# A change to a kernel

A Trainium2 kernel in raw Bass for eight cores. Each change is traced through the code before it is run; then its result is given, and at the end why.

## The inputs

From the reference program:

~~~python
D_MODEL = 1024
BATCH = 1
SEQ = 256
DEPTH = 4
DEC_BATCH = 1
DEC_SEQ = 512
PAST_LEN = 128
N_MIXERS = 3
N_A = (DEPTH + 2) // 3
N_B = (DEPTH + 1) // 3
N_C = DEPTH // 3
W_TOK = D_MODEL
N_MEM = 256
MEM_HEADS = 4
MEM_HEAD_DIM = 64
W_MEM = MEM_HEADS * MEM_HEAD_DIM
W_BRANCH = W_TOK + W_MEM
CONV_WIDTH = 31
RWKV_HEAD = 64
RWKV_HEADS = W_TOK // RWKV_HEAD
RANK_W = 64
RANK_A = 64
P_B = 3 * W_TOK + RANK_W + RANK_A
NA_HEAD_DIM = 64
NA_HEADS = W_TOK // NA_HEAD_DIM
GRID_W = 64
WIN_R = 8
WIN_C = 16
IN_A = 2 * W_TOK + W_MEM + W_BRANCH
IN_B = P_B + W_MEM + W_BRANCH
IN_C = 3 * W_TOK + W_MEM + W_BRANCH
RMS_EPS = 1e-6
LN_EPS = 1e-5
GN_EPS = 64e-5
DECAY_SCALE = math.exp(-0.5)
NEG_INF = -1e30
kernel_name = "hybrid_conv_rwkv7_natten_encoder"
_drawn_inputs = setup_inputs
def setup_inputs(seed: int = 0) -> dict:
    key = jax.random.key(seed)
    ks = jax.random.split(key, 32)
    f32 = jnp.float32
    def nrm(k, shape, scale):
        return jax.random.normal(k, shape, f32) * scale
    D = D_MODEL
    return {
        "x_prompt": nrm(ks[0], (BATCH, SEQ, D), 1.0),
        "x_sample": nrm(ks[1], (DEC_BATCH, DEC_SEQ, D), 1.0),
        "mem_prompt": nrm(ks[2], (BATCH, N_MEM, D), 1.0),
        "mem_sample": nrm(ks[3], (DEC_BATCH, N_MEM, D), 1.0),
        "pre_norm": 1.0 + nrm(ks[4], (DEPTH, D), 0.02),
        "post_norm": 1.0 + nrm(ks[5], (DEPTH, D), 0.02),
        "mem_norm": 1.0 + nrm(ks[6], (DEPTH, D), 0.02),
        "w_mem_kv": nrm(ks[7], (DEPTH, D, 2 * W_MEM), D ** -0.5),
        "a_w_in": nrm(ks[8], (N_A, D, IN_A), D ** -0.5),
        "a_conv_w": nrm(ks[9], (N_A, CONV_WIDTH, W_TOK), CONV_WIDTH ** -0.5),
        "a_conv_b": nrm(ks[10], (N_A, W_TOK), 0.02),
        "a_ln_g": 1.0 + nrm(ks[11], (N_A, W_TOK), 0.02),
        "a_ln_b": nrm(ks[12], (N_A, W_TOK), 0.02),
        "a_w_out": nrm(ks[13], (N_A, W_BRANCH, D), W_BRANCH ** -0.5),
        "b_w_in": nrm(ks[14], (N_B, D, IN_B), D ** -0.5),
        "b_mu": jax.random.uniform(ks[15], (N_B, 2, P_B), f32),
        "b_w0": nrm(ks[16], (N_B, 2, W_TOK), 0.5),
        "b_w_up": nrm(ks[17], (N_B, 2, RANK_W, W_TOK), 0.5 * RANK_W ** -0.5),
        "b_a0": nrm(ks[18], (N_B, 2, W_TOK), 0.3),
        "b_a_up": nrm(ks[19], (N_B, 2, RANK_A, W_TOK), 0.5 * RANK_A ** -0.5),
        "b_k_k": 0.85 + nrm(ks[20], (N_B, W_TOK), 0.05),
        "b_k_a": 1.0 + nrm(ks[21], (N_B, W_TOK), 0.05),
        "b_r_k": nrm(ks[22], (N_B, RWKV_HEADS, RWKV_HEAD), 0.1),
        "b_ln_g": 1.0 + nrm(ks[23], (N_B, W_TOK), 0.02),
        "b_ln_b": nrm(ks[24], (N_B, W_TOK), 0.02),
        "b_w_out": nrm(ks[25], (N_B, W_BRANCH, D), W_BRANCH ** -0.5),
        "c_w_in": nrm(ks[26], (N_C, D, IN_C), D ** -0.5),
        "c_rpb": nrm(ks[27], (N_C, NA_HEADS, 2 * WIN_R - 1, 2 * WIN_C - 1), 0.1),
        "c_w_out": nrm(ks[28], (N_C, W_BRANCH, D), W_BRANCH ** -0.5),
    }
def setup_inputs(seed=0):
    import zlib
    import numpy as np
    out = dict(_drawn_inputs(seed))
    spreads = {}
    factors = {'mem_norm': 8.0,
     'b_k_k': 21.907,
     'b_ln_g': 3.752,
     'b_ln_b': 7.703,
     'a_ln_g': 3.343,
     'a_ln_b': 4.075,
     'c_rpb': 8.0}
    for name, (base, spread) in spreads.items():
        noise = np.random.default_rng([zlib.crc32(name.encode()), seed]).standard_normal(out[name].shape)
        drawn = base * np.exp(spread * noise) if base else spread * noise
        out[name] = __import__('jax').numpy.asarray(drawn.astype(out[name].dtype))
    for name, factor in factors.items():
        out[name] = (out[name] * factor).astype(out[name].dtype)
    return out
~~~

## The kernel

This version passes the check below. Parts that the changes do not touch are left out, as marked.

~~~python
import math
from contextlib import ExitStack
import concourse.bass as bass
import numpy as np
from concourse import mybir
F32 = mybir.dt.float32
F32R = mybir.dt.float32r
ACT = mybir.ActivationFunctionType
ALU = mybir.AluOpType
AX_X = mybir.AxisListType.X
P = 128
D = 1024
KD = D // P
KB = (D + 256) // P
PART_LAYERS = (1, 2)
PART, REST = KD, KB - KD
N = 512
MEM = 256
# ... lines 19 to 28 left out
L = LOCAL_OUT + 2 * HALO
WINDOWS = max(GROUP_CORES)
QT = L // 2
KINDS = (0, 1, 2, 0)
LAYERS = len(KINDS)
WIDTH = (N, N, L, L)
ROWS = (P, P, QT, QT)
MEM_UNITS = [2 * w // r for w, r in zip(WIDTH, ROWS)]
MEM_FIRST = [sum(MEM_UNITS[:l]) for l in range(LAYERS + 1)]
RMS_EPS, LN_EPS, GN_EPS = 1e-6, 1e-5, 64e-5
DECAY = math.exp(-0.5)
HEAD_SCALE = 64 ** -0.5
C = 64
# ... lines 42 to 45 left out
BPAR = 15
MU, W0, A0, KG, KA, RK, LNG, LNB = 0, 6, 8, 10, 11, 12, 13, 14
APAR = TAPS + 3
NEG = -1e30
RING = 4
AV_AT = 384
def share(total, parts):
    return [total * (n + 1) // parts - total * n // parts for n in range(parts)]
GATES_AHEAD = (5, 0, 2, 4)
# ... lines 55 to 76 stand in the diff
    steps = (8 - GATES_AHEAD[l] - GATES_WITHIN[l] - GATES_BEHIND[l] + 4 * (l == 0)) * KD - FIRST_GAP[l]
    first, *others = share(steps, 2 * u)
# ... lines 79 to 87 stand in the diff
def takes(g):
    out = {"S0": pe_plan(g - 1).get("M3", "").count("p") if g else 0}
    for at, steps in pe_plan(g).items():
        if at in TAKEN_IN:
# ... lines 92 to 99 left out
    for l, kind in enumerate(KINDS):
# ... lines 101 to 119 left out
class Serial:
    def __init__(self, eng):
        self.eng, self.count = eng, {}
    def go(self, sem, ins):
        ins.then_inc(sem, 1)
        self.count[sem.name] = self.count.get(sem.name, 0) + 1
    def do(self, sem, ins):
        self.go(sem, ins)
        self.settle(sem)
    def settle(self, sem):
        self.eng.wait_ge(sem, self.count[sem.name])
def trunk_kernel(nc, x, mem, w_mem, w_a, w_b, w_c, w_out, gains, a_par, b_par, lora_up, bias,
# ... lines 132 to 136 left out
    with ctx:
        def sem(name):
            return ctx.enter_context(nc.semaphore(name))
        def sb(name, *shape, stack=ctx, dtype=F32):
            return stack.enter_context(nc.sbuf_tensor(name, [P, *shape], dtype))
        ps = ctx.enter_context(nc.psum_tensor("ps", [P, 8, 512], F32))
        xn = sb("xn", KD, N)
        ring = sb("ring", RING, KB * P)
        br = sb("br", KB, N)
# ... lines 146 to 151 stand in the diff
        sq = sb("sq", 2, N, stack=region)
        rstd = sb("rstd", N, stack=region)
        memr = sb("memr", KD, MEM, stack=region)
        memn = sb("memn", KD, MEM, stack=region)
# ... lines 156 to 160 left out
        z_out = sb("z_out", KD, N, stack=region)
# ... lines 162 to 207 left out
        xk, sg, cum, dd, kk, ysum, bon, g_tmp = (sb(n, N, stack=wkv) for n in
            ("xk", "sg", "cum", "dd", "kk", "ysum", "bon", "g_tmp"))
        tmp = sg
# ... lines 211 to 219 left out
        spill = nc.dram_tensor("spill", (P, KD, N), F32, kind="Internal").ap()
        const_in, y_out, x_spilled, x_back = (sem(n) for n in ("const_in", "y_out", "x_spilled", "x_back"))
        mem_in, x_in = ([sem(f"{n}{s}") for s in range(QUARTERS)] for n in ("mem_in", "x_in"))
        apar_in, bpar_in, up_in, bias_in, mask_in, keep_in = (sem(n) for n in
# ... lines 224 to 231 stand in the diff
        bm_ready, mem_scaled, mem_back, kv_back = (sem(n) for n in ("bm_ready", "mem_scaled", "mem_back", "kv_back"))
# ... lines 233 to 252 stand in the diff
        def conv_bank(i):
            return 3 if i % 2 == 0 else 7
        taps_before = [8 * sum(t[1] for t in CONV_TAPS[:la]) for la in range(2)]
        adds_before = [8 * sum(t[1] - 1 for t in CONV_TAPS[:la]) for la in range(2)]
        conv_ps_before = [8 * sum(t[2] > 0 for t in CONV_TAPS[:la]) for la in range(2)]
# ... lines 258 to 263 stand in the diff
            return 2 * l + 2
        def branch(k):
# ... lines 266 to 279 left out
        def _(sp):
            quarter = [slice(KD // QUARTERS * n, KD // QUARTERS * (n + 1)) for n in range(QUARTERS)]
            for n, blocks in enumerate(quarter):
                sp.dma_start(memr[:, blocks, :], mem[:, blocks, :]).then_inc(mem_in[n], 16)
                if n == 0:
                    sp.dma_start(square[:, :, :], square_c).then_inc(const_in, 16)
                    sp.dma_start(gain[:, :], gains).then_inc(const_in, 16)
# ... lines 287 to 355 left out
        def _(pe):
# ... lines 357 to 417 left out
            def part_steps(l, done):
                w = WIDTH[l]
                for i in range(8):
                    n = num[l, "part", i, 0]
                    for k in range(PART):
# ... lines 423 to 429 left out
                        if k == PART - 1:
                            ins.then_inc(cols_done, 1)
                        yield
            def rest_tile(l, i):
# ... lines 434 to 439 left out
                for k in range(REST):
                    at = (t * REST + k) * P
# ... lines 442 to 457 stand in the diff
                for i in range(2, 4):
# ... lines 459 to 461 left out
                    for c in range(2):
                        for k in range(KD):
                            ins = mm(ps[:, n % 2, c * P:(c + 1) * P], memn[:, k, c * P:(c + 1) * P],
                                     ring[:, n % RING, k * P:(k + 1) * P], start=k == 0, stop=k == KD - 1)
                            if k == KD - 1 and c == 1:
                                ins.then_inc(cols_done, 1)
# ... lines 468 to 472 left out
            def attention_units(a, first, n, rows, s_mm, turned, v_ready, v_of, fill, gaps):
# ... lines 474 to 479 left out
                for u in range(n):
# ... lines 481 to 490 left out
                    ins.then_inc(tp_done[a], 1)
# ... lines 492 to 496 left out
                    for h in range(2):
                        for c in range(chunks):
                            at = (h * chunks + c) * rows
                            ins = mm(ps[64 * h:64 * h + 64, 5, AV_AT:AV_AT + rows], v_of(u, h, c),
                                     probs_t[:, at:at + rows], start=c == 0, stop=c == chunks - 1)
# ... lines 502 to 508 stand in the diff
                src = x_of(l)[1]
                if kind == 2:
                    for p in range(2):
                        project(l, "pairs", p, 1, xn, N, None if p else (normed, in_norm(l)))
                        values(l, p)
                    pe.wait_ge(picked, 2 * (WINDOWS + 1))
                for i in range(4):
                    project(l, "q", i, 0, src, w, None if i or kind == 2 else (normed, in_norm(l)))
                if kind == 0:
                    la = l // 3
                    def taps(i):
# ... lines 520 to 522 left out
                        pe.wait_ge(glu_done, 9 * la + i + 2)
                        pe.wait_ge(diag_done, diag_before[la] + (i + 1) * pe_taps)
                        if i >= 2:
                            pe.wait_ge(conv_done, 8 * la + i - 1)
# ... lines 527 to 530 left out
                        ins.then_inc(conv_ps, 1)
# ... lines 532 to 546 left out
                if kind == 0:
                    pe.wait_ge(conv_done, 8 * (la + 1))
                    for k in range(KD):
                        ins = mm(ps[:, 2, 0:w], ones, z_out[:, k, 0:w], start=k == 0, stop=k == KD - 1)
                    ins.then_inc(mean_done, 1)
# ... lines 552 to 558 stand in the diff
                    pe.wait_ge(kv_back, 16)
                mk, mv = memory_of(l)
                tiles = w // rows
                def mem_scores(u):
                    hp, t = u // tiles, u % tiles
                    for h in range(2):
                        r = slice(64 * h, 64 * h + 64)
                        ins = mm(ps[0:rows, score_bank(u) + h, 0:MEM], mq[r, hp, t * rows:(t + 1) * rows], mk[r, hp, :],
# ... lines 567 to 595 left out
                    pe.wait_ge(gated[1], 32)
                elif kind == 1:
# ... lines 598 to 611 stand in the diff
                            yield
                            pe.wait_ge(up_act, q * 4 + 2 * d + 2)
                            pe.wait_ge(bon_in, q * 2 + d + 1)
# ... lines 615 to 628 stand in the diff
                        def heads(out, lhs, rhs_, **kw):
                            for h in range(2):
                                r = slice(64 * h, 64 * h + 64)
                                ins = mm(out[r], lhs[r], rhs_[r], **kw)
                            return ins
                        def each(b, d, lhs, rhs_, sem_):
                            for c in range(QUAD):
                                ins = heads(ps[:, bank(d, b), c * C:(c + 1) * C], lhs[:, d, c, :], rhs_[:, d, c, :],
                                            start=True, stop=True)
                            ins.then_inc(sem_, 1)
# ... lines 639 to 644 left out
                        def pairs(b, d, rows):
# ... lines 646 to 648 left out
                            ins.then_inc(q_pairs, 1)
                        def turn(b, at, d, rows):
                            for c in range(QUAD):
                                for h in range(2):
                                    r = slice(64 * h, 64 * h + 64)
                                    ins = mm(ps[r, bank(d, b), at + c * C:at + (c + 1) * C], tokens(rows, d, c)[r], ident[r, r],
                                             start=True, stop=True)
                            return ins
                        pe.wait_ge(prepared, (p + 1) * PREPARED)
                        for d in range(2):
                            if g:
# ... lines 660 to 668 stand in the diff
                        for d in range(2):
                            if g:
# ... lines 671 to 698 left out
                        for m in range(QUAD):
# ... lines 700 to 723 left out
                            for d in range(2):
# ... lines 725 to 728 left out
                                heads(out, bt[:, d, c, :], unew[:, d, c, :], start=False, stop=True).then_inc(c_s, 1)
# ... lines 730 to 739 left out
                    def later_pairs():
                        for p in range(2, 8):
                            yield from pair_steps(p)
# ... lines 743 to 749 stand in the diff
                        return gap
                    for _ in pair_steps(0):
# ... lines 752 to 756 left out
                    projection = later_pairs()
                    for p in range(8):
                        prepared_ = prepare(p + 1) if p < 7 else iter(())
                        normed_ = group_norm(p - 1) if p else iter(())
# ... lines 761 to 767 left out
                    pe.wait_ge(g_done, 8 * GN_DONE)
# ... lines 769 to 771 left out
                for i in range(8):
                    (rest_tile if l in PART_LAYERS else out_tile)(l, i)
                    if i >= 2:
# ... lines 775 to 785 stand in the diff
            f = nc.scalar.activation
            def take(l, name, i, s, dst, func, **kw):
# ... lines 788 to 790 left out
            def square(q, k, src, w):
                if 8 * q + k >= 2:
                    act.wait_ge(sq_used, 8 * q + k - 1)
                a_.go(sq_ready, f(sq[:, k % 2, 0:w], src[:, k, 0:w], ACT.Square))
            def squares(q, src, w, ready):
                for k in range(KD):
# ... lines 797 to 804 stand in the diff
                    return lambda: take(l, "mem", i, 0, mk[:, i, :], ACT.Copy)
                def values():
# ... lines 807 to 822 left out
            def attention_units(a, first, n, rows, src, turned, after, gaps):
                keys = 512 if a else 256
                def exp(u):
                    act.wait_ge(sc_max[a], first + u + 1)
                    for h in range(2):
                        a_.do(ex_done[a], f(exps[0:rows, u % 2, h * keys:(h + 1) * keys], src(u, h), ACT.Exp,
                                            bias=stat[0:rows, u % 2, h:h + 1], accum_out=stat[0:rows, u % 2, 2 + h:3 + h]))
                exp(0)
                for u in range(n):
# ... lines 832 to 838 left out
                        act.wait_ge(av_done[a], first + u)
# ... lines 840 to 845 stand in the diff
            mean_root(in_norm(0), N)
            memory(0)
            for l in range(LAYERS):
                kind, w, rows = KINDS[l], WIDTH[l], ROWS[l]
# ... lines 850 to 863 left out
                if kind == 0:
                    la = l // 3
                    first_tap, count, pe_taps = CONV_TAPS[la]
                    act.wait_ge(apar_in, 16 * (la + 1))
                    def tap_products(i, which):
                        act.wait_ge(glu_done, 9 * la + i + 2)
# ... lines 870 to 876 left out
                    for i in range(8):
# ... lines 878 to 882 left out
                        act.wait_ge(glu_done, 9 * la + i + 1)
# ... lines 884 to 902 left out
                if kind == 0:
                    for k in range(KD):
                        act.wait_ge(centred, 8 * la + k + 1)
                        if k >= 2:
# ... lines 907 to 914 stand in the diff
                        a_.do(l_silu, f(z_out[:, k, 0:w], z_out[:, k, 0:w], ACT.Silu, scale=apar[:, b + 1:b + 2],
                                        bias=apar[:, b + 2:b + 3]))
                attention_units(0, MEM_FIRST[l], MEM_UNITS[l], rows,
# ... lines 918 to 927 left out
                elif kind == 1:
# ... lines 929 to 936 left out
                    def prepare(q):
                        now = q % 2
                        for d in range(2):
                            if d or q:
                                act.wait_ge(kk_done, q * 2 + d)
# ... lines 942 to 948 left out
                            act.wait_ge(kk_raw, q * 2 + d + 1)
                            a_.go(kk_sq, f(tmp[:, :], kk[:, :], ACT.Square))
                            a_.go(decays, f(dd[:, :], cum[:, :], ACT.Exp, scale=-DECAY))
# ... lines 952 to 966 stand in the diff
                        def flat(buf, d):
# ... lines 968 to 1061 left out
        def _(pool):
# ... lines 1063 to 1073 left out
            for l in range(LAYERS):
# ... lines 1075 to 1100 left out
                elif KINDS[l] == 1:
# ... lines 1102 to 1111 left out
                    def prepare(q):
                        now = q % 2
                        def par(c):
                            return bpar[:, q * BPAR + c:q * BPAR + c + 1]
                        for d in range(2):
# ... lines 1117 to 1120 left out
                            if d or q:
                                pool.wait_ge(prepared, q * PREPARED + 1 if d else q * PREPARED)
# ... lines 1123 to 1128 left out
                            pool.wait_ge(summed, q * 2 + d + 1)
                            g_.do(less, nc.gpsimd.tensor_tensor(dx[:, now, d, :], cum[:, :], sg[:, :], ALU.subtract))
# ... lines 1131 to 1137 stand in the diff
                                                                  one_minus_ka[:, q:q + 1], ALU.mult, ALU.add))
                            yield
                    def work(p, qn, steps):
# ... lines 1141 to 1161 left out
                    pool.wait_ge(g_done, 8 * GN_DONE)
# ... lines 1163 to 1172 left out
        def _(dve):
            v_ = Serial(dve)
# ... lines 1175 to 1193 stand in the diff
                def heads(buf, u):
                    return buf[0:rows, u % 2, 0:2 * keys].rearrange("p (h k) -> p h k", h=2)
                def top(u):
                    dve.wait_ge(sc_done[a], first + u + 1)
                    src = ps[0:rows, score_bank(u):score_bank(u) + 2, 0:keys]
                    if bias_of:
                        v_.do(sc_biased[a], ve.tensor_tensor(heads(scores, u), src, bias_of(u), ALU.add))
                        src = heads(scores, u)
# ... lines 1202 to 1218 left out
            def pick_window():
                for src, dst in ((xT, loc_x), (xn, loc_n)):
                    v_.do(picked, ve.memset(dst[:, :, :], 0.0))
                    for c in range(WINDOWS):
                        at = c * LOCAL_OUT - HALO
# ... lines 1224 to 1231 stand in the diff
                x_now, out_now = x_of(l)
                if kind == 0:
                    la = l // 3
                    dve.wait_ge(apar_in, 16 * (la + 1))
                    own, count, pe_taps = CONV_TAPS[la]
                    v_.do(glu_done, ve.memset(z_pad[:, :, :], 0.0))
                    def add_others(i):
                        dst = z_out[:, i, 0:w]
                        dve.wait_ge(tap_added, adds_before[la] + (i + 1) * (count - 1))
                        last = ve.tensor_tensor(dst, dst, z_pool[:, i % 2, 0:w], ALU.add)
                        if pe_taps:
                            v_.do(pool_sum, last)
                            dve.wait_ge(conv_ps, conv_ps_before[la] + i + 1)
                            last = ve.tensor_tensor(dst, dst, ps[:, conv_bank(i), 0:w], ALU.add)
                        v_.do(conv_done, last)
                    for i in range(8):
# ... lines 1248 to 1252 left out
                        if i >= 2:
                            dve.wait_ge(tap_ready, taps_before[la] + (i - 1) * count)
                            if pe_taps:
                                dve.wait_ge(conv_ps, conv_ps_before[la] + i - 1)
# ... lines 1257 to 1269 left out
                    add_others(7)
                    dve.wait_ge(mean_done, la + 1)
# ... lines 1272 to 1283 stand in the diff
                    hp, t = u // tiles, u % tiles
                    dst = br[:, KD + hp, t * rows:(t + 1) * rows]
                    v_.go(gated[0], ve.tensor_tensor(dst, dst, ps[:, 5, AV_AT:AV_AT + rows], ALU.mult))
                attention_units(0, MEM_FIRST[l], MEM_UNITS[l], rows, None, mem_gate)
                if kind == 0:
# ... lines 1289 to 1293 left out
                    for k in range(KD):
                        dve.wait_ge(l_silu, 8 * la + k + 1)
# ... lines 1296 to 1315 left out
                elif kind == 1:
# ... lines 1317 to 1324 left out
                    def par(p, c):
                        return bpar[:, p * BPAR + c:p * BPAR + c + 1]
                    def prepare(q):
                        now = q % 2
                        for d in range(2):
# ... lines 1330 to 1346 left out
                            dve.wait_ge(ke_raw, q * 2 + d + 1)
# ... lines 1348 to 1350 left out
                            dve.wait_ge(bon_ps, q * 2 + d + 1)
                            if d == 0:
                                v_.do(bon_done, ve.tensor_tensor(bonus[:, now, :], xv_, ps[:, 4, :], ALU.mult))
                            else:
# ... lines 1355 to 1366 stand in the diff
                            v_.go(prepared, ve.tensor_tensor(ke_, ke_, cum[:, :], ALU.mult))
                            v_.go(prepared, ve.tensor_tensor(xr_, xr_, dd[:, :], ALU.mult))
# ... lines 1369 to 1376 left out
                    def group_norm(p):
# ... lines 1378 to 1392 stand in the diff
                        dst = br[:, p, :]
                        if p >= 8 - GATES_LATE[l]:
# ... lines 1395 to 1471 left out
                if l in PART_LAYERS:
                    dve.wait_ge(cols_taken, num[l, "part", 7, 0] + 1)
                    for i in range(8):
# ... lines 1475 to 1480 left out
                        ve.tensor_tensor(out, out, ps[:, 2 + t, 0:w], ALU.add).then_inc(rest_added(l, i)[0], 1)
                if l == 1:
# ... lines 1483 to 1489 stand in the diff
                norm(out_norm(l), w, residual, (keep[:, :], keep[:, :], keep_here[:, :], None)[l])
                if l == 1:
                    norm(in_norm(2), N, scale_by(2, xT, xn, N))
# ... lines 1493 to 1535 left out
    at = np.arange(L) + c * LOCAL_OUT - HALO
# ... lines 1537 to 1542 left out
    bias = rpb.reshape(8, 2, 15, 31)[:, :, dr, dc].reshape(8, 2, 2, QT, N).transpose(0, 3, 2, 1, 4)
# ... lines 1544 to 1556 left out
    par = []
    for j in range(2):
        rows = np.concatenate([a["a_conv_w"][j], a["a_conv_b"][j:j + 1], a["a_ln_g"][j:j + 1], a["a_ln_b"][j:j + 1]], 0)
# ... lines 1560 to 1562 left out
    rows = [mu[d, n * D:(n + 1) * D] for d in range(2) for n in range(3)]
    rows += [a["b_w0"][0, 0], a["b_w0"][0, 1], a["b_a0"][0, 0], a["b_a0"][0, 1], a["b_k_k"][0], a["b_k_a"][0],
             a["b_r_k"][0].reshape(-1), a["b_ln_g"][0], a["b_ln_b"][0]]
    rows = np.stack(rows).reshape(BPAR, KD, P).transpose(2, 1, 0).reshape(P, -1)
# ... lines 1567 to 1599 left out
~~~

## The check

Each version is built for the chip and then run in the instruction-level simulator with its race detector on. The run must end, and the outputs must be finite and agree with the reference within bounds. A version can fail by a data race, a semaphore race, a deadlock, NaN or inf, wrong values, a read of memory that it has not written, or a refusal by the build. The simulator fills memory that was never written with NaN and refuses most reads of bytes that still belong to an earlier tile. The race detector takes semaphore waits and drains, with what follows from them, as order. Queue order serves between TensorE's matmuls and transposes, except in the row-tile case below; on another engine it does not order a compute instruction's write after an earlier compute instruction's read, whatever the distance. It also counts as data races, when nothing orders them, two engines on one PSUM bank and 32-partition quadrant, reads included; two matmuls from different row tiles of one tiling mode into one bank and quadrant; and two Pool instructions in which different Q7 cores both read or both write the same 16 partitions, the cores being counted from each operand's start partition. A wait on an engine's compute instruction covers its earlier compute instructions. Most reads of SBUF or PSUM bytes last written under another tensor's name are refused, padding included.

## Change 1, to the kernel above

~~~diff
--- before.py
+++ after.py
@@ -55,22 +55,22 @@
 GATES_WITHIN = (1, 0, 0, 2)
 GATES_BEHIND = (0, 4, 0, 0)
 GATES_LATE = (0, 1, 0, 0)
-BEHIND_STEPS = share((GATES_BEHIND[1] - GATES_LATE[1] + 3) * KD, 6)
-PE_PLAN = ({"S0": "p", "S1": "pg", "A2": "g", "A3": "U", "B1": "p", "B2": "p", "B3": "pp", "B4": "pp", "B5": "p",
-            "R0": "p", "U0": "p", "M0": "B", "M1": "Kp"},
+BEHIND_STEPS = share((GATES_BEHIND[1] - GATES_LATE[1] + 3) * KD, 8)
+PE_PLAN = ({"S0": "p", "S1": "pg", "A2": "g", "A3": "g", "A4": "U", "B1": "p", "B2": "p", "B3": "pp", "B4": "pp", "B5": "p",
+            "R0": "p", "U0": "p", "M1": "BKp", "M2": "W"},
            {"S0": "p", "S1": "pU", "B1": "pp", "B2": "pp", "B3": "pp", "B4": "pB", "B5": "K",
-            "R0": "p", "U0": "p", "M1": "p"})
+            "R0": "p", "U0": "p", "M1": "Wp"})
 LATE_PAIRS = 2
-LATE_PLAN = ({"S0": "pp", "S1": "pg", "A2": "g", "A3": "U", "A4": "p", "B1": "pp", "B2": "p", "B3": "p",
-              "B4": "pp", "B5": "p", "R0": "p", "U0": "p", "M0": "B", "M1": "Kp", "M3": "p"},
+LATE_PLAN = ({"S0": "pp", "S1": "pg", "A2": "g", "A3": "g", "A4": "Up", "B1": "pp", "B2": "p", "B3": "p",
+              "B4": "pp", "B5": "p", "R0": "p", "U0": "p", "M1": "BKp", "M2": "W", "M3": "p"},
              {"S0": "pp", "S1": "pU", "A4": "p", "B1": "pp", "B2": "p", "B3": "pp", "B4": "pB", "B5": "K",
-              "R0": "p", "U0": "p", "M1": "p", "M3": "p"})
-DVE_PLAN = ({"S1": "g", "L2": "g", "L3": "s", "L4": "gs", "L5": "gs", "M0": "g", "M1": "gs", "M2": "gs", "M3": "s"},
-            {"S1": "ss", "L1": "s", "L2": "s", "L3": "s", "L5": "s", "M0": "s", "M1": "s", "M2": "s", "M3": "s"})
-ACT_PLAN = ({"A1": "g", "A3": "gs", "M0": "s", "M3": "s"}, {"S1": "s", "A4": "s", "M1": "s"})
+              "R0": "p", "U0": "p", "M1": "Wp", "M3": "p"})
+DVE_PLAN = ({"S1": "g", "L2": "g", "L3": "g", "L4": "gs", "L5": "gs", "M0": "s", "M1": "ss", "M2": "s", "M3": "s"},
+            {"S1": "s", "L1": "s", "L2": "s", "L3": "s", "L5": "s", "M0": "s", "M1": "s", "M2": "s", "M3": "s"})
+ACT_PLAN = ({"A1": "g", "A2": "g", "A4": "s", "M0": "s", "M1": "s"}, {"S1": "ss", "A4": "s", "M0": "s", "M3": "s"})
 TAKEN_IN = {"S0": "S1", "S1": "A1", "A1": "A2", "B1": "A2", "B2": "A3", "B3": "A4", "A4": "A5", "B4": "A5", "B5": "M0",
-            "R0": "M0", "U0": "M1", "M0": "M1", "M1": "M2", "M2": "M3"}
-POOL_PLAN = ({1: 1, 2: 1, 4: 1, 5: 3}, {2: 1, 3: 1})
+            "R0": "M0", "U0": "M1", "M1": "M2", "M2": "M3"}
+POOL_PLAN = ({1: 1, 2: 1, 5: 4}, {2: 1, 3: 1})
 FIRST_GAP = (10, 0, 0, 8)
 GATE_GAPS = []
 for l, u in enumerate(MEM_UNITS):
@@ -79,9 +79,9 @@
     GATE_GAPS.append([first + FIRST_GAP[l]] + others)
 NA_STEPS = 3 * KD
 NA_GAPS = [5] * 12 + [6] * 12 + [10] * 4 + [9] * 4
-LAST_STEPS = (8, 14)
-PREPARED = 17
-GN_DONE = 5
+LAST_STEPS = (8, 8, 8)
+PREPARED = 15
+GN_DONE = 3
 PAIR_TILES = {0: 2, 1: 3, 2: 3}
 def pe_plan(g):
     return (LATE_PLAN if g // QUADS >= 8 - LATE_PAIRS else PE_PLAN)[g % QUADS]
@@ -146,6 +146,8 @@
         gain = sb("gain", 12 * KD)
         square = sb("square", 3, P)
         pick_c = sb("pick_c", WINDOWS)
+        eps = sb("eps", 3)
+        token_root = sb("token_root", 2, 8)
         ident, ones, bones = square[:, 0, :], square[:, 1, :], square[:, 2, :]
         region = ExitStack()
         xT = sb("xT", KD, N, stack=region)
@@ -224,8 +226,8 @@
             ("apar_in", "bpar_in", "up_in", "bias_in", "mask_in", "keep_in"))
         ring_in = [sem(f"ring_in{s}") for s in range(RING)]
         cols_done, cols_taken = sem("cols_done"), sem("cols_taken")
-        sq_ready, sq_used, ms_taken, root, inverse, scaled, normed, picked = (sem(n) for n in
-            ("sq_ready", "sq_used", "ms_taken", "root", "inverse", "scaled", "normed", "picked"))
+        sq_ready, sq_used, eps_set, root, inverse, spread, kept_done, scaled, normed, picked = (sem(n) for n in
+            ("sq_ready", "sq_used", "eps_set", "root", "inverse", "spread", "kept_done", "scaled", "normed", "picked"))
         sc_done, sc_biased, sc_max, ex_done, p_inv, p_done, tp_done, pt_done, av_done, gated = (
             [sem(f"{n}{a}") for a in range(2)] for n in
             ("sc_done", "sc_biased", "sc_max", "ex_done", "p_inv", "p_done", "tp_done", "pt_done", "av_done", "gated"))
@@ -233,20 +235,20 @@
         glu_done, conv_done, diag_done, conv_ps = (sem(n) for n in ("glu_done", "conv_done", "diag_done", "conv_ps"))
         conv_taps = [sem("conv_even"), sem("conv_odd")]
         tap_ready, tap_added, pool_sum = sem("tap_ready"), sem("tap_added"), sem("pool_sum")
-        mean_done, centred, lsq_ready, lsq_used, l_ms, l_root, l_inv, l_scaled, l_silu, l_gated = (sem(n) for n in
-            ("mean_done", "centred", "lsq_ready", "lsq_used", "l_ms", "l_root", "l_inv", "l_scaled", "l_silu", "l_gated"))
+        mean_done, centred, lsq_ready, lsq_used, l_root, l_inv, l_spread, l_scaled, l_silu, l_gated = (sem(n) for n in
+            ("mean_done", "centred", "lsq_ready", "lsq_used", "l_root", "l_inv", "l_spread", "l_scaled", "l_silu", "l_gated"))
         w_zero, lora_mix, lora_shift, lora_act = (sem(n) for n in ("w_zero", "lora_mix", "lora_shift", "lora_act"))
         shifted, mixed, up_done, up_act, summed, less, decays = (sem(n) for n in
             ("shifted", "mixed", "up_done", "up_act", "summed", "less", "decays"))
-        ke_raw, kk_raw, kk_sq, kk_ss, kk_max, kk_root, kk_done, prepared, bon_in, bon_ps, bon_done = (sem(n) for n in
-            ("ke_raw", "kk_raw", "kk_sq", "kk_ss", "kk_max", "kk_root", "kk_done", "prepared", "bon_in", "bon_ps", "bon_done"))
+        ke_raw, kk_raw, kk_sq, kk_ss, kk_root, kk_max, kk_inv, kk_wide, kk_done, prepared, bon_in, bon_ps, bon_done = (sem(n) for n in
+            ("ke_raw", "kk_raw", "kk_sq", "kk_ss", "kk_root", "kk_max", "kk_inv", "kk_wide", "kk_done", "prepared", "bon_in", "bon_ps", "bon_done"))
         q_pairs, q_turn, q_masked, q_turned, q_levels = (sem(n) for n in
             ("q_pairs", "q_turn", "q_masked", "q_turned", "q_levels"))
         i_prod, i_taken, i_next, i_x = (sem(n) for n in ("i_prod", "i_taken", "i_next", "i_x"))
         c_r, c_rt, c_u, c_ut, c_s, c_st, c_y, c_yt, c_aged = (sem(n) for n in
             ("c_r", "c_rt", "c_u", "c_ut", "c_s", "c_st", "c_y", "c_yt", "c_aged"))
-        g_mean, g_centred, g_sq, g_var, g_eps, g_root, g_done = (sem(n) for n in
-            ("g_mean", "g_centred", "g_sq", "g_var", "g_eps", "g_root", "g_done"))
+        g_mean, g_centred, g_sq, g_var, g_root, g_inv, g_wide, g_done = (sem(n) for n in
+            ("g_mean", "g_centred", "g_sq", "g_var", "g_root", "g_inv", "g_wide", "g_done"))
         hi_w, lo_w, hi_br, lo_br = (sem(n) for n in ("hi_w", "lo_w", "hi_br", "lo_br"))
         part_added, rest_done = sem("part_added"), sem("rest_done")
         block = ctx.enter_context(nc.Block())
@@ -258,6 +260,10 @@
         diag_before = [8 * sum(t[2] for t in CONV_TAPS[:la]) for la in range(2)]
         def score_bank(u):
             return 2 if u % 2 == 0 else 6
+        TAKEN, SPREAD = 6, 7
+        def by_token(w):
+            rows = P if w % P == 0 else QT
+            return rows, w // rows
         def in_norm(l):
             return 2 * l + 1
         def out_norm(l):
@@ -442,16 +448,37 @@
                     ins = mm(ps[:, 2 + t, 0:w], ring[:, n % RING, at:at + P], br[:, branch(PART + k), 0:w],
                              start=k == 0, stop=k == REST - 1)
                 ins.then_inc(rest_done if t < 3 else cols_done, 1)
+            def token_sums(bank, src, k):
+                rows, parts = by_token(src.shape[-1])
+                for c in range(parts):
+                    ins = mm(ps[0:rows, bank, c:c + 1], src[:, c * rows:(c + 1) * rows], ones[:, 0:1],
+                             start=k == c == 0, stop=k == KD - 1 and c == parts - 1)
+                return ins
+            def spread_tokens(bank, heads, w, which=0):
+                rows, parts = by_token(w)
+                m = P // heads
+                for c in range(parts):
+                    for h in range(heads):
+                        at = c * heads + h
+                        ins = mm(ps[h * m:(h + 1) * m, bank, c * rows:(c + 1) * rows],
+                                 token_root[0:rows, which, at:at + 1].to_broadcast([rows, m]), ident[0:rows, 0:rows],
+                                 start=True, stop=True)
+                return ins
             def sum_steps(q, w):
                 if q:
-                    pe.wait_ge(ms_taken, q)
+                    pe.wait_ge(root, q)
                 for k in range(KD):
                     pe.wait_ge(sq_ready, 8 * q + k + 1)
-                    mm(ps[:, 6, 0:w], ones, sq[:, k % 2, 0:w], start=k == 0, stop=k == KD - 1).then_inc(sq_used, 1)
+                    token_sums(TAKEN, sq[:, k % 2, 0:w], k).then_inc(sq_used, 1)
                     yield
             def sum_squares(q, w):
                 for _ in sum_steps(q, w):
                     pass
+            def spread_root(q, w):
+                if q:
+                    pe.wait_ge(normed, 8 * q)
+                pe.wait_ge(inverse, q + 1)
+                spread_tokens(SPREAD, 1, w).then_inc(spread, 1)
             def memory_steps(l):
                 for i in range(2):
                     yield from project_steps(l, "mem", i, 0, memn, MEM, None if i else (mem_scaled, l))
@@ -502,7 +529,9 @@
                     ins.then_inc(av_done[a], 1)
             pe.wait_ge(const_in, 48)
             sum_squares(0, MEM)
+            spread_root(0, MEM)
             sum_squares(in_norm(0), N)
+            spread_root(in_norm(0), N)
             memory(0)
             for l in range(LAYERS):
                 kind, w, rows = KINDS[l], WIDTH[l], ROWS[l]
@@ -552,7 +581,9 @@
                     fill(GATES_WITHIN[l] * KD)
                     for k in range(KD):
                         pe.wait_ge(lsq_ready, 8 * la + k + 1)
-                        mm(ps[:, 4, 0:w], ones, sq[:, k % 2, 0:w], start=k == 0, stop=k == KD - 1).then_inc(lsq_used, 1)
+                        token_sums(4, sq[:, k % 2, 0:w], k).then_inc(lsq_used, 1)
+                    pe.wait_ge(l_inv, la + 1)
+                    spread_tokens(2, 1, w).then_inc(l_spread, 1)
                 pe.wait_ge(cols_taken, num[l, "q", 3, 0] + 1)
                 pe.wait_ge(cols_taken, num[l, "mem", 3, 0] + 1)
                 if l == 2:
@@ -598,14 +629,19 @@
                     project(l, "lora", 0, 0, xn, N)
                     def bank(d, n):
                         return 2 + 3 * d + n
+                    def head_sums(bank, src):
+                        for c in range(N // P):
+                            ins = mm(ps[:, bank, 2 * c:2 * c + 2], src[:, c * P:(c + 1) * P], bones[:, 0:P:64],
+                                     start=True, stop=True)
+                        return ins
                     def prepare(q):
                         for d in range(2):
                             pe.wait_ge(up_in, q * 16 + 16)
                             pe.wait_ge(lora_act, 4)
                             if q or d:
-                                pe.wait_ge(kk_max, q * 2 + d)
+                                pe.wait_ge(kk_done, q * 2 + d)
                             if q >= 2 and d == 0:
-                                pe.wait_ge(g_eps, q - 1)
+                                pe.wait_ge(g_done, GN_DONE * (q - 2) + 1)
                             for b in range(2):
                                 r = slice(64 * b, 64 * b + 64)
                                 mm(ps[:, (4, 7)[b], :], up[r, d, :], tw[r, d, :], start=True, stop=True).then_inc(up_done, 1)
@@ -615,14 +651,20 @@
                             mm(ps[:, 4, :], bones, bon[:, :], start=True, stop=True).then_inc(bon_ps, 1)
                             yield
                             pe.wait_ge(kk_sq, q * 2 + d + 1)
-                            mm(ps[:, 7, :], bones, tmp[:, :], start=True, stop=True).then_inc(kk_ss, 1)
+                            head_sums(7, tmp).then_inc(kk_ss, 1)
+                            yield
+                            pe.wait_ge(kk_inv, q * 2 + d + 1)
+                            spread_tokens(7, 2, N).then_inc(kk_wide, 1)
                             yield
                     def group_norm(p):
                         pe.wait_ge(c_yt, p * 4 + 4)
                         mm(ps[:, 4, :], bones, ysum[:, :], start=True, stop=True).then_inc(g_mean, 1)
                         yield
                         pe.wait_ge(g_sq, p + 1)
-                        mm(ps[:, 7, :], bones, g_tmp[:, :], start=True, stop=True).then_inc(g_var, 1)
+                        head_sums(7, g_tmp).then_inc(g_var, 1)
+                        yield
+                        pe.wait_ge(g_inv, p + 1)
+                        spread_tokens(7, 2, N, 1).then_inc(g_wide, 1)
                         yield
                     def work(p, qn, gap):
                         g = p * QUADS + qn
@@ -660,9 +702,9 @@
                                 pe.wait_ge(c_st, 18 * p if qn == 0 else 18 * p + 10)
                             pairs(0, d, av)
                         if qn == 0 or p < 7:
-                            pe.wait_ge(kk_max, 2 * p + 2 + qn)
+                            pe.wait_ge(kk_done, 2 * p + 2 + qn)
                         if p and qn:
-                            pe.wait_ge(g_eps, p)
+                            pe.wait_ge(g_done, GN_DONE * (p - 1) + 1)
                         for d in range(2):
                             turn(2, 0, d, av)
                             turn(2, QUAD * C, d, ke).then_inc(q_turn, 1)
@@ -743,7 +785,7 @@
                         yield from gate_steps(range(8 - GATES_LATE[l], 8))
                         yield from part_steps(l, lambda p: pe.wait_ge(g_done, GN_DONE * (p + 1)))
                     def gaps(g, projection, prepared_, normed_):
-                        steps = {"p": projection, "g": normed_, "U": prepared_, "B": prepared_, "K": prepared_}
+                        steps = {"p": projection, "g": normed_, "U": prepared_, "B": prepared_, "K": prepared_, "W": prepared_}
                         def gap(at):
                             for kind_ in pe_plan(g).get(at, ""):
                                 next(steps[kind_], None)
@@ -775,11 +817,15 @@
                         next(sums)
                 for _ in sums:
                     pass
+                spread_root(out_norm(l), w)
                 if l + 1 < LAYERS:
                     keys_values = filler(memory_steps(l + 2) if l < 2 else iter(()))
                     keys_values(3 * KD)
-                    sum_squares(in_norm(l + 1), WIDTH[l + 1] if l + 1 != 2 else N)
-                    keys_values(KD)
+                    next_w = WIDTH[l + 1] if l + 1 != 2 else N
+                    sum_squares(in_norm(l + 1), next_w)
+                    keys_values(KD // 2)
+                    spread_root(in_norm(l + 1), next_w)
+                    keys_values(KD // 2)
         @block.scalar
         def _(act):
             a_ = Serial(act)
@@ -797,8 +843,9 @@
                     ready(k)
                     square(q, k, src, w)
             def mean_root(q, w):
-                act.wait_ge(ms_taken, q + 1)
-                a_.go(root, f(rstd[:, 0:w], rstd[:, 0:w], ACT.Sqrt))
+                rows, parts = by_token(w)
+                act.wait_ge(sq_used, 8 * q + 8)
+                a_.go(root, f(token_root[0:rows, 0, 0:parts], ps[0:rows, TAKEN, 0:parts], ACT.Sqrt, scale=1.0 / D, bias=eps[0:rows, 0:1]))
             def take_memory(l, i):
                 mk, mv = memory_of(l)
                 if i < 2:
@@ -840,6 +887,7 @@
                     dst, from_ = turned
                     a_.do(pt_done[a], f(dst, from_, ACT.Copy))
                     after(gaps[2 * u + 1])
+            act.wait_ge(eps_set, 3)
             squares(0, memr, MEM, lambda k: act.wait_ge(mem_in[k * QUARTERS // KD], 16))
             mean_root(0, MEM)
             squares(in_norm(0), xT, N, lambda k: act.wait_ge(x_in[k * QUARTERS // KD], 16))
@@ -907,8 +955,8 @@
                             act.wait_ge(lsq_used, 8 * la + k - 1)
                         a_.do(lsq_ready, f(sq[:, k % 2, 0:w], z_out[:, k, 0:w], ACT.Square))
                     after(GATES_WITHIN[l] * KD)
-                    act.wait_ge(l_ms, la + 1)
-                    a_.do(l_root, f(rstd[:, 0:w], rstd[:, 0:w], ACT.Sqrt))
+                    act.wait_ge(lsq_used, 8 * (la + 1))
+                    a_.do(l_root, f(token_root[0:rows, 0, 0:w // rows], ps[0:rows, 4, 0:w // rows], ACT.Sqrt, scale=1.0 / D, bias=eps[0:rows, 1:2]))
                     for k in range(KD):
                         act.wait_ge(l_scaled, 8 * la + k + 1)
                         b = k * APAR + TAPS
@@ -952,15 +1000,16 @@
                             a_.go(decays, f(dx[:, now, d, :], dx[:, now, d, :], ACT.Exp, scale=-DECAY))
                             a_.go(decays, f(cum[:, :], cum[:, :], ACT.Exp, scale=DECAY))
                             yield
-                            act.wait_ge(kk_max, q * 2 + d + 1)
-                            a_.do(kk_root, f(tmp[:, :], tmp[:, :], ACT.Sqrt))
+                            act.wait_ge(kk_ss, q * 2 + d + 1)
+                            a_.do(kk_root, f(token_root[:, 0, :], ps[:, 7, 0:8], ACT.Sqrt))
+                            yield
                             yield
                     def group_norm(p):
                         act.wait_ge(g_centred, p + 1)
                         a_.do(g_sq, f(g_tmp[:, :], ysum[:, :], ACT.Square))
                         yield
-                        act.wait_ge(g_eps, p + 1)
-                        a_.do(g_root, f(g_tmp[:, :], g_tmp[:, :], ACT.Sqrt))
+                        act.wait_ge(g_var, p + 1)
+                        a_.do(g_root, f(token_root[:, 1, :], ps[:, 7, 0:8], ACT.Sqrt, scale=1.0 / 64, bias=eps[:, 2:3]))
                         yield
                     def work(p, qn, gap):
                         g = p * QUADS + qn
@@ -1131,7 +1180,7 @@
                             yield
                             pool.wait_ge(mixed, q * 6 + 3 * d + 2)
                             if d:
-                                pool.wait_ge(prepared, q * PREPARED + 8)
+                                pool.wait_ge(prepared, q * PREPARED + 7)
                             g_.go(kk_raw, nc.gpsimd.tensor_scalar(kk[:, :], xk[:, :], par(KG), None, ALU.mult))
                             pool.wait_ge(up_act, q * 4 + 2 * d + 2)
                             g_.go(ke_raw, nc.gpsimd.tensor_scalar(ke[:, now, d, :], av[:, now, d, :], par(KA),
@@ -1175,19 +1224,19 @@
             ve = nc.vector
             stt = ve.scalar_tensor_tensor
             def norm(q, w, k_op, kept=None):
-                dve.wait_ge(sq_used, 8 * q + 8)
-                v_.do(ms_taken, ve.tensor_scalar(rstd[:, 0:w], ps[:, 6, 0:w], 1.0 / D, RMS_EPS, ALU.mult, ALU.add))
+                rows, parts = by_token(w)
                 dve.wait_ge(root, q + 1)
-                v_.do(inverse, ve.reciprocal(rstd[:, 0:w], rstd[:, 0:w]))
+                v_.go(inverse, ve.reciprocal(token_root[0:rows, 0, 0:parts], token_root[0:rows, 0, 0:parts]))
+                dve.wait_ge(spread, q + 1)
                 if kept is not None:
-                    v_.do(inverse, ve.tensor_tensor(rstd[:, 0:w], rstd[:, 0:w], kept, ALU.mult))
+                    v_.do(kept_done, ve.tensor_tensor(rstd[:, 0:w], ps[:, SPREAD, 0:w], kept, ALU.mult))
                 for k in range(KD):
                     k_op(k)
                 v_.settle(normed)
             def scale_by(row, src, dst, w):
                 def k_op(k):
                     v_.go(normed, stt(dst[:, k, 0:w], src[:, k, 0:w], gain[:, row * KD + k:row * KD + k + 1],
-                                      rstd[:, 0:w], ALU.mult, ALU.mult))
+                                      ps[:, SPREAD, 0:w], ALU.mult, ALU.mult))
                 return k_op
             def attention_units(a, first, n, rows, bias_of, gate):
                 keys = 512 if a else 256
@@ -1224,8 +1273,10 @@
                         a, b = max(at, 0), min(at + L, N)
                         part = dst[:, :, a - at:b - at]
                         v_.do(picked, stt(part, src[:, :, a:b], pick_c[:, c:c + 1], part, ALU.mult, ALU.add))
+            for n, value in enumerate((RMS_EPS, LN_EPS, GN_EPS)):
+                v_.go(eps_set, ve.memset(eps[:, n:n + 1], value))
             dve.wait_ge(const_in, 48)
-            norm(0, MEM, lambda k: v_.go(normed, ve.tensor_tensor(memr[:, k, :], memr[:, k, :], rstd[:, 0:MEM], ALU.mult)))
+            norm(0, MEM, lambda k: v_.go(normed, ve.tensor_tensor(memr[:, k, :], memr[:, k, :], ps[:, SPREAD, 0:MEM], ALU.mult)))
             norm(in_norm(0), N, scale_by(0, xT, xn, N))
             for l in range(LAYERS):
                 kind, w, rows = KINDS[l], WIDTH[l], ROWS[l]
@@ -1272,12 +1323,11 @@
                     for k in range(KD):
                         v = z_out[:, k, 0:w]
                         v_.do(centred, stt(v, ps[:, 2, 0:w], -1.0 / D, v, ALU.mult, ALU.add))
-                    dve.wait_ge(lsq_used, 8 * (la + 1))
-                    v_.do(l_ms, ve.tensor_scalar(rstd[:, 0:w], ps[:, 4, 0:w], 1.0 / D, LN_EPS, ALU.mult, ALU.add))
                     dve.wait_ge(l_root, la + 1)
-                    v_.do(l_inv, ve.reciprocal(rstd[:, 0:w], rstd[:, 0:w]))
+                    v_.go(l_inv, ve.reciprocal(token_root[0:rows, 0, 0:w // rows], token_root[0:rows, 0, 0:w // rows]))
+                    dve.wait_ge(l_spread, la + 1)
                     for k in range(KD):
-                        v_.go(l_scaled, ve.tensor_tensor(z_out[:, k, 0:w], z_out[:, k, 0:w], rstd[:, 0:w], ALU.mult))
+                        v_.go(l_scaled, ve.tensor_tensor(z_out[:, k, 0:w], z_out[:, k, 0:w], ps[:, 2, 0:w], ALU.mult))
                 dve.wait_ge(cols_taken, num[l, "q", 3, 0] + 1)
                 tiles = w // rows
                 def mem_gate(u):
@@ -1355,12 +1405,13 @@
                                 v_.do(prepared, ve.tensor_tensor(bon[:, :], xv_, ps[:, 4, :], ALU.mult))
                                 v_.do(bon_done, ve.tensor_tensor(bonus[:, now, :], bonus[:, now, :], bon[:, :], ALU.add))
                             yield
-                            dve.wait_ge(kk_ss, q * 2 + d + 1)
-                            v_.go(kk_max, ve.tensor_scalar(tmp[:, :], ps[:, 7, :], 1e-24, None, ALU.max))
-                            yield
                             dve.wait_ge(kk_root, q * 2 + d + 1)
-                            v_.do(prepared, ve.reciprocal(tmp[:, :], tmp[:, :]))
-                            v_.do(kk_done, ve.tensor_tensor(kk[:, :], kk[:, :], tmp[:, :], ALU.mult))
+                            small = token_root[:, 0, :]
+                            v_.do(kk_max, ve.tensor_scalar(small, small, 1e-12, None, ALU.max))
+                            v_.go(kk_inv, ve.reciprocal(small, small))
+                            yield
+                            dve.wait_ge(kk_wide, q * 2 + d + 1)
+                            v_.do(kk_done, ve.tensor_tensor(kk[:, :], kk[:, :], ps[:, 7, :], ALU.mult))
                             yield
                             dve.wait_ge(decays, q * 6 + 3 * d + 3)
                             v_.go(prepared, ve.tensor_tensor(av_, av_, cum[:, :], ALU.mult))
@@ -1378,15 +1429,11 @@
                         dve.wait_ge(g_mean, p + 1)
                         v_.do(g_centred, stt(ysum[:, :], ps[:, 4, :], -1.0 / 64, ysum[:, :], ALU.mult, ALU.add))
                         yield
-                        dve.wait_ge(g_var, p + 1)
-                        v_.go(g_eps, ve.tensor_scalar(g_tmp[:, :], ps[:, 7, :], 1.0 / 64, GN_EPS, ALU.mult, ALU.add))
+                        dve.wait_ge(g_root, p + 1)
+                        v_.go(g_inv, ve.reciprocal(token_root[:, 1, :], token_root[:, 1, :]))
                         yield
-                        dve.wait_ge(g_root, p + 1)
-                        v_.go(g_done, ve.reciprocal(g_tmp[:, 0:N // 2], g_tmp[:, 0:N // 2]))
-                        yield
-                        v_.do(g_done, ve.reciprocal(g_tmp[:, N // 2:N], g_tmp[:, N // 2:N]))
-                        yield
-                        v_.do(g_done, stt(ysum[:, :], ysum[:, :], par(p, LNG), g_tmp[:, :], ALU.mult, ALU.mult))
+                        dve.wait_ge(g_wide, p + 1)
+                        v_.do(g_done, stt(ysum[:, :], ysum[:, :], par(p, LNG), ps[:, 7, :], ALU.mult, ALU.mult))
                         yield
                         v_.do(g_done, stt(ysum[:, :], ysum[:, :], par(p, LNB), bonus[:, p % 2, :], ALU.add, ALU.add))
                         yield
@@ -1483,7 +1530,8 @@
                     dve.wait_ge(x_back, 16)
                 def residual(k):
                     out, res = out_now[:, k, 0:w], x_now[:, k, 0:w]
-                    v_.do(scaled, stt(out, out, gain[:, (4 + l) * KD + k:(4 + l) * KD + k + 1], rstd[:, 0:w], ALU.mult, ALU.mult))
+                    v_.do(scaled, stt(out, out, gain[:, (4 + l) * KD + k:(4 + l) * KD + k + 1],
+                                      rstd[:, 0:w] if l < LAYERS - 1 else ps[:, SPREAD, 0:w], ALU.mult, ALU.mult))
                     v_.go(normed, ve.tensor_tensor(res, res, out, ALU.add))
                 if l < LAYERS - 1:
                     dve.wait_ge(keep_in, (16, 48, 48)[l])
~~~

### Trace

1. The diff in order.
- Plans: BEHIND_STEPS is cut in 8 rather than 6; the PE, DVE, ACT, Pool and TAKEN_IN plans move; "W" is a new step.
- Constants: LAST_STEPS becomes (8, 8, 8), PREPARED 15, GN_DONE 3.
- SBUF: `eps` and `token_root` are new, 12 + 64 bytes per partition.
- Semaphores: ms_taken, l_ms, g_eps go; eps_set, spread, kept_done, l_spread, kk_inv, kk_wide, g_inv, g_wide come.
- PE helpers: token_sums, spread_tokens and spread_root, with bank 6 for sums and bank 7 for the spread root.
- PE layer norm: sums in bank 4, spread into bank 2.
- PE kind 1: head_sums and spreads in bank 7; the waits become kk_done and g_done.
- ACT: roots are read from PSUM into token_root, with an eps bias except in kk_root.
- Pool: the prepared wait goes from +8 to +7.
- DVE: reciprocals on token_root; scaling reads ps[:, 7] or ps[:, 2].

2. Does token_sums accumulate correctly? It writes `ps[0:rows, bank, c:c+1]` with `start=k == c == 0`. For w=512, rows=128, parts=4. At k=0, c=0 the first matmul clears the bank's bits over all its quadrants; c=1..3 find them clear and overwrite; k=1..7 add; k=7, c=3 stops. The Trainium skill's PSUM page gives this idiom for groups in disjoint columns. For w=256, parts=2. The local layers use QT rows and two parts, with the same partitions for both. The sums are right.

3. Does spread_tokens give each token its root? The stationary operand repeats token_root[:, which, at] over m columns and the moving operand is ident, so out[i, j] = root[j]. With two heads, at = 2c+h matches head_sums columns 2c:2c+2 from `bones[:, 0:P:64]`. Every group opens and closes in one matmul, so clearing bits harms no value.

4. Is token_root safe across norms? ACT writes it for q=1 after sq_used >= 16. Those matmuls follow spread_root(0) on PE, and spread_root(0) waited for inverse >= 1. A PE wait covers earlier PE instructions, so the old root has been read. eps is written by three DVE memsets, and ACT waits `eps_set, 3` before its first use. Both are ordered.

5. Can the norm spread overwrite bank 7 while DVE reads it? spread_root(q) waits normed >= 8q: at q=1 that is 8, at q=2 it is 16. Each norm adds eight. The next layer's first projection waits on normed before later bank 7 users. For the residual with kept, DVE settles kept_done and then uses rstd. Bank 6 has root >= q before reuse. This closes.

6. Kind 1, bank 7. For q=1, d=0: kk_ss, ACT kk_root, DVE kk_max and kk_inv, PE kk_wide, DVE kk_done 3. Quad 1 of p=0 waits `kk_done, 2*p+2+qn` = 3 before turning into banks 4 and 7. For q=7, d=1 kk_done reaches 16, the wait of p=7, qn=0. Group norm p has g_var, g_root, g_inv, g_wide, then g_done 3p+1; the next up projection waits 3(q-2)+1. The reads are covered.

7. Step counts. DVE "s" was 6+10 and is 7+9; "g" was 7 and is 5, matching centred, inverse, two stt and the final gate. ACT "s" is 3+5 for four yields per d. PE prepare has four yields per d, matching U, B, K, W. Removing one reciprocal in each d changes PREPARED from 17 to 15 and the Pool wait from 8 to 7. GN_DONE loses two reciprocals. The placement of gaps inside quad work is left out, so a cycle there cannot be fully excluded.

8. Layer norm, bank 2. PE writes the mean sums into bank 2. DVE centres from it, and PE's spread waits `l_inv, la + 1`, later than all eight centred reads on DVE. ACT reads bank 4 after lsq_used >= 8, and DVE's l_inv follows l_root. The write into bank 2 is therefore ordered.

9. What orders the new reads of bank 2 before its next write? After `l_spread, la + 1` DVE issues eight products reading `ps[:, 2, 0:w]`, incrementing l_scaled from 8·la+1 to 8·la+8. Previously these products read rstd in SBUF. PE, after `spread_tokens(2, 1, w).then_inc(l_spread, 1)`, goes on with
`pe.wait_ge(cols_taken, num[l, "q", 3, 0] + 1)` and
`pe.wait_ge(cols_taken, num[l, "mem", 3, 0] + 1)`.
mem_scores(0) then writes `ps[0:rows, score_bank(u) + h, 0:MEM]`, with score_bank(0) = 2: bank 2 for h=0 and bank 3 for h=1.

10. Could cols_taken cover the eight products? The q columns are projected before the taps. On ACT, the printed layer-norm block ends in Silu and attention_units follows directly, so the q takes precede that block. The memory columns of layer 0 come from memory(0), before the loop. Both counts can therefore be met before l_scaled moves. kv_back is for l == 2 only. None of these waits follows the products.

11. Could the attention prologue cover them? Its opening lines are left out. Printed waits on l_scaled exist only on ACT, for Silu. The DVE score reduction waits for sc_done and comes after the write, so it cannot protect it. In layer 0, first = 0, so no earlier memory unit gives a wait. The old code needed none here: the centred reads were covered through lsq_ready.

12. Trip by trip for l=0: PE increments l_spread to 1, finds cols_taken satisfied and starts mem_scores(0) into bank 2, all quadrants. DVE is only beginning product k=0, with k=1..7 still to read the same bank. The Trainium skill's PSUM page says a TensorE write and a VectorE read on one bank and quadrant collide. Overwriting the root would also spoil later products, but the detector meets the unordered pair first. Layer 3 repeats the pattern.

13. Weighed: sums, spreads, token_root, bank 7 and the counters close on printed waits. The layer-norm scaling from bank 2 has no printed wait before the first memory score, and it is reached early, in layer 0. A hidden gap cycle is only possible, while this overlap is direct. The forecast is a PSUM data race on bank 2.

Verdict before the run: it fails with a data race (chance of passing: 13 in 100).

### Result

The version failed with a data race.

~~~text
PsumBankConflict: PSUM bank conflict (core 0): DVE READ(ps) and the earlier PE WRITE(ps) both use PSUM bank 2, partitions 0-31, and nothing orders them: the earlier instruction is PE instruction #355 and engine DVE is only synchronized with PE instructions through #354.
Prior Instruction I-935 :  PE Matmult out=[dt.float32@ps_set+1024:[[4096, 128], [1, 256]]] in=[dt.float32@mk_mv_set:[[2048, 64], [1, 256]], dt.float32@mq_set:[[1024, 64], [1, 128]]] start_tensor_calc=True stop_tensor_calc=True tile_size=(64, 128) tile_position=(0, 0) 
Current Instruction I-16232 : DVE TensorTensor out=[dt.float32@z_out_set:[[4096, 128], [1, 512]]] in=[dt.float32@z_out_set:[[4096, 128], [1, 512]], dt.float32@ps_set+1024:[[4096, 128], [1, 512]]] op=AluOpType.mult  update:S[l_scaled]++1
~~~

## Trying a fix

Steps 9 to 12 found it. PE #355 is the `mem_scores(0)` matmul writing bank 2 from mk_mv and mq; the DVE multiply reading `ps[:, 2, 0:w]` into z_out knows PE only through #354, the spread's last instruction. PE needs a wait for all eight `l_scaled` counts.

~~~diff
--- before.py
+++ after.py
@@ -585,4 +585,5 @@
                     pe.wait_ge(l_inv, la + 1)
                     spread_tokens(2, 1, w).then_inc(l_spread, 1)
+                    pe.wait_ge(l_scaled, 8 * (la + 1))
                 pe.wait_ge(cols_taken, num[l, "q", 3, 0] + 1)
                 pe.wait_ge(cols_taken, num[l, "mem", 3, 0] + 1)
~~~

The eight products need only `l_spread`, already issued, so the wait adds no cycle. It places every read of bank 2 before the first score in layers 0 and 3, with totals 8 and 16. Later increments follow the next `l_spread`, so the semaphore is ordered. The printed DVE reads of the spread roots in bank 7 are covered by `normed`, `kk_done` and `g_done`. The remaining risk is a second fault in kind 1's moved steps, whose placement is partly left out. Chance of passing: 80 in 100.

The patched version passed the check.

The run confirms that waiting for the eight `l_scaled` counts closes the reported pair and that no second fault follows in the simulator; the patched version was not run on a chip. This cures the fault, since the last read of the root in bank 2 now precedes the write. It gives up any overlap of the products with the first memory scores. The wait could equally stand after the two `cols_taken` waits.

## Why change 1 failed

The rule comes from the check: two engines on one PSUM bank and quadrant need an order between them, reads included. Before the change the products read `rstd` in SBUF, and the centring reads of bank 2 were covered through `lsq_ready`.

A chip would be harmed. The Trainium skill's PSUM page says that a TensorE write and a VectorE read on one bank and quadrant collide, giving an error and wrong data. The scores would also overwrite the root (not run).

The trace in hindsight. The forecast was right, and by the real cause. Step 9 decided it: it set the eight new bank 2 reads against the next PE write there. Steps 10 and 11 then ruled out `cols_taken` and the score reduction as cover. Step 11 rested partly on the left-out opening of `attention_units`, and the message confirms that nothing there orders the pair. Step 7 left open a cycle in the quad gaps. The patched version keeps those plans and runs to the end, so that doubt is settled in the simulator. The layer 3 repeat in step 12 was not run to a report; the added wait covers it with `la` at 1.

To carry over. When a change makes an engine read a value directly from PSUM instead of an SBUF copy, find the next access of that bank and quadrant by another engine, a read included, and check that its waits, with what follows from them, cover the last of the new reads, not only the value's production.
